# A change to a kernel

A Trainium2 kernel in Tile. Each change is traced through the code before it is run; then its result is given, and at the end why.

## The inputs

From the reference program:

~~~python
D_MODEL = 2048
BATCH = 1
SEQ = 1024
DEPTH = 1
D_MIX = D_MODEL
POOL_WIDTH = D_MIX // 2
N_POOL_GROUPS = 4
POOL_GROUP_WIDTH = POOL_WIDTH // N_POOL_GROUPS
POOL_WINDOWS = (2, 4, 8, 16)
ATTN_WIDTH = D_MIX - POOL_WIDTH
HEAD_DIM = 128
N_HEADS = ATTN_WIDTH // HEAD_DIM
N_KV_HEADS = 2
HEAD_GROUP = N_HEADS // N_KV_HEADS
IDX_HEADS = 16
IDX_DIM = 64
TOPK_MAX = 256
ATTN_BLOCK = 128
N_BUCKETS = 32
MAX_DISTANCE = 128
N_GROUPS = 4
EXPERTS_PER_GROUP = 8
N_EXPERTS = N_GROUPS * EXPERTS_PER_GROUP
TOPK_EXPERTS = 2
D_EXPERT = D_MODEL // 4
MOE_BLOCK = 128
EPS = 1e-6
NEG_INF = -1e30
P_IN = (POOL_WIDTH + N_HEADS * HEAD_DIM + 2 * N_KV_HEADS * HEAD_DIM
        + IDX_HEADS * IDX_DIM + IDX_DIM + IDX_HEADS)
kernel_name = "hybrid_pool_dsa_hmoe_block"
_drawn_inputs = setup_inputs
def setup_inputs(seed: int = 0) -> dict:
    key = jax.random.key(seed)
    ks = jax.random.split(key, 20)
    f32 = jnp.float32
    nrm = lambda k, shape, sc: jax.random.normal(k, shape, f32) * sc
    return {
        "x": nrm(ks[0], (BATCH, SEQ, D_MODEL), 1.0),
        "c": nrm(ks[1], (BATCH, D_MODEL), 1.0),
        "w_ada": nrm(ks[2], (DEPTH, D_MODEL, 6 * D_MODEL), 0.5 * D_MODEL ** -0.5),
        "b_ada": nrm(ks[3], (DEPTH, 6 * D_MODEL), 0.02),
        "g_mix": 1.0 + nrm(ks[4], (DEPTH, D_MODEL), 0.05),
        "w_in": nrm(ks[5], (DEPTH, D_MODEL, P_IN), D_MODEL ** -0.5),
        "w_pool": nrm(ks[6], (DEPTH, N_POOL_GROUPS, POOL_GROUP_WIDTH, POOL_GROUP_WIDTH), POOL_GROUP_WIDTH ** -0.5),
        "pool_scale": 1.0 + nrm(ks[7], (DEPTH, POOL_WIDTH), 0.1),
        "rel_bias": nrm(ks[8], (N_BUCKETS, N_HEADS), 0.5),
        "w_out": nrm(ks[9], (DEPTH, D_MIX, D_MODEL), D_MIX ** -0.5),
        "g_ffn": 1.0 + nrm(ks[10], (DEPTH, D_MODEL), 0.05),
        "w_group": nrm(ks[11], (DEPTH, D_MODEL, N_GROUPS), D_MODEL ** -0.5),
        "b_group": nrm(ks[12], (DEPTH, N_GROUPS), 0.01),
        "w_router": nrm(ks[13], (DEPTH, D_MODEL, N_EXPERTS), D_MODEL ** -0.5),
        "b_router": nrm(ks[14], (DEPTH, N_EXPERTS), 0.01),
        "w_gate": nrm(ks[15], (DEPTH, N_EXPERTS, D_MODEL, D_EXPERT), D_MODEL ** -0.5),
        "w_up": nrm(ks[16], (DEPTH, N_EXPERTS, D_MODEL, D_EXPERT), D_MODEL ** -0.5),
        "w_down": nrm(ks[17], (DEPTH, N_EXPERTS, D_EXPERT, D_MODEL), D_EXPERT ** -0.5),
        "g_final": 1.0 + nrm(ks[18], (D_MODEL,), 0.05),
    }
def setup_inputs(seed=0):
    import zlib
    import numpy as np
    out = dict(_drawn_inputs(seed))
    spreads = {}
    factors = {'g_mix': 3.957, 'rel_bias': 4.409, 'g_ffn': 3.101, 'b_group': 8.0, 'b_router': 8.0}
    for name, (base, spread) in spreads.items():
        noise = np.random.default_rng([zlib.crc32(name.encode()), seed]).standard_normal(out[name].shape)
        drawn = base * np.exp(spread * noise) if base else spread * noise
        out[name] = __import__('jax').numpy.asarray(drawn.astype(out[name].dtype))
    for name, factor in factors.items():
        out[name] = (out[name] * factor).astype(out[name].dtype)
    return out
~~~

## The kernel

This version passes the check below. Parts that the changes do not touch are left out, as marked.

~~~python
import math
from collections import deque
from contextlib import ExitStack
import concourse.bass as bass
import concourse.tile as tile
from concourse import mybir
from concourse._compat import with_exitstack
F32 = mybir.dt.float32
F32R = mybir.dt.float32r
BF16 = mybir.dt.bfloat16
I32 = mybir.dt.int32
AF = mybir.ActivationFunctionType
OP = mybir.AluOpType
AX = mybir.AxisListType
PSUM = bass.MemoryType.PSUM
DRAM = bass.MemoryType.DRAM
P = 128
D = 2048
KT = D // P
S = 1024
HT = 512
NB = S // P
# ... lines 23 to 27 left out
CAP, CAP2, NBIG = 112, 64, 16
NE = 32
# ... lines 30 to 36 left out
def t5_steps():
    out, nxt = [], 1
    for rel in range(16, 129):
        b = int(math.log(rel / 16) / math.log(8) * 16 + 1e-9)
        while nxt <= b and nxt <= 15:
# ... lines 42 to 44 left out
class Later:
# ... lines 46 to 50 left out
    def pump(self, amount):
        self.credit += amount
        while self.q and self.credit > 0:
            c, fn = self.q.popleft()
# ... lines 55 to 58 left out
    def drain(self):
        while self.q:
            self.q.popleft()[1]()
@with_exitstack
def hybrid_block(ctx, tc, x, c, w_ada, b_ada, g_mix, w_in, w_pool, pool_scale, rel_bias, w_out,
# ... lines 64 to 71 left out
    def scratch(name, shape, dt=F32):
        return dram.tile(shape, dt, name=name)
    qT_d = [scratch(f"qT_d{i}", [1024, S]) for i in range(2)]
    yT_d = scratch("yT_d", [1024, S])
    oT_d = scratch("oT_d", [1024, S])
    kT_d = [scratch(f"kT_d{i}", [256, S]) for i in range(2)]
    v_d = [scratch(f"v_d{i}", [S, 256]) for i in range(2)]
# ... lines 79 to 85 stand in the diff
    last = tc.keep_in_program_order
    def mm_ps():
        return psum.tile([P, 512], F32, name="mm", bufs=4)
    def tr_ps():
        return psum.tile([P, 512], F32, name="tr", bufs=4)
    def split(hi, lo, src, pin=None):
        for i in (nc.scalar.copy(hi, src), nc.vector.tensor_sub(lo, src, hi.bitcast(F32))):
            if pin:
                pin(i)
    def mm3(o, a, b, first, final, pin=None):
        i = nc.tensor.matmul(o, a[0], b[0], start=first, stop=False)
        if pin:
            pin(i)
        nc.tensor.matmul(o, a[0], b[1], start=False, stop=False)
        nc.tensor.matmul(o, a[1], b[0], start=False, stop=final)
    ident = cst.tile([P, P], F32, name="ident")
    before = cst.tile([P, P], BF16, name="before")
# ... lines 103 to 106 left out
    pid = cst.tile([P, 1], F32, name="pid")
    nc.gpsimd.iota(pid, pattern=[[0, 1]], base=0, channel_multiplier=1,
                   allow_small_or_imprecise_dtypes=True)
    def rstd(r, ss):
        n = r.shape[-1]
        nc.vector.tensor_scalar(r, ss, 1.0 / D, EPS, op0=OP.mult, op1=OP.add)
# ... lines 113 to 117 left out
        nc.vector.tensor_scalar(z, z, -0.5, 1.5, op0=OP.mult, op1=OP.add)
# ... lines 119 to 131 left out
    with ExitStack() as es:
# ... lines 133 to 135 left out
        for hf in (1, 0):
# ... lines 137 to 142 left out
        wst = es.enter_context(tc.tile_pool(name="wst", bufs=2))
# ... lines 144 to 146 left out
        nc.gpsimd.iota(jp, pattern=[[1, P]], base=0, channel_multiplier=-1)
        nc.vector.tensor_scalar(ident, jp, 0.0, None, op0=OP.is_equal)
        nc.vector.tensor_scalar(before, jp, 0.0, None, op0=OP.is_gt)
        def evt():
            return ev.tile([P, 528], F32, name="ev")
        def load_w(col0, k0, nk, w):
            wt = max(w, P)
            raw = wst.tile([P, nk, wt], F32, name="wraw")
# ... lines 155 to 164 left out
        def fetch():
            if plan:
                key = plan.popleft()
# ... lines 168 to 175 left out
        def tick(rate, at, of, fill, cols=1):
# ... lines 177 to 180 left out
        def col(col0, rate, fill=(), bank=mm_ps, by_half=False, ps=None, width=P, pin=None, t0=0):
            ps = ps or [bank(), bank()]
            fill = list(fill)
# ... lines 184 to 198 left out
        def key(g, fill=()):
# ... lines 200 to 212 left out
        def pool_mix(pl, g, wp, ps, bank):
            w = WIN[g]
            wph, wpl = wp
            us, zs = {}, [None, None]
# ... lines 217 to 223 left out
            def mix(hf, i):
# ... lines 225 to 247 left out
                if hf == 0:
                    cn = sm.tile([P, 16], F32, name="cn")
                    nc.gpsimd.iota(cn, pattern=[[1, 16]], base=1, channel_multiplier=0,
                                   allow_small_or_imprecise_dtypes=True)
# ... lines 252 to 257 left out
        def pair(g, bank, rate=0, fill=(), before=None):
            fill = list(fill)
# ... lines 260 to 277 left out
        def pool_fill(g, wp, ps, pl, bank, at=(1, 8, 11, 14, 22, 26)):
# ... lines 279 to 293 left out
        for t in range(NB):
# ... lines 295 to 306 left out
            for k2 in range(KT // 2):
                pt = tr_ps()
# ... lines 309 to 326 left out
        for hf in range(2):
# ... lines 328 to 338 left out
        def scaled(k_):
# ... lines 340 to 342 left out
            pa = tr_ps()
# ... lines 344 to 424 left out
        ps = pair(3, mm_ps, before=ahead)
# ... lines 426 to 428 left out
        ps = pair(2, tr_ps, fill=f)
# ... lines 430 to 432 left out
        ps = col(C_KI, RATE, f, width=80)
# ... lines 434 to 547 left out
        with e1:
            ix = e1.enter_context(tc.tile_pool(name="ix", bufs=1, reuse_waits="tile"))
# ... lines 550 to 575 left out
            def score(m, ps):
                held = {}
                def stack(a, hf):
                    r0 = a * 64
# ... lines 580 to 607 left out
            for m in range(8):
                fill = score(m, nxt)
# ... lines 610 to 615 left out
            for b in range(NB):
                dg = sc[b][:, b * P:(b + 1) * P]
                nc.gpsimd.affine_select(dg, dg, pattern=[[-1, P]], compare_op=OP.is_ge, fill=NEG,
                                        base=0, channel_multiplier=1)
            topk(range(2, NB), (6, 7))
        with ExitStack() as e1:
# ... lines 622 to 634 left out
            def bucket():
# ... lines 636 to 640 left out
                nc.gpsimd.iota(rl, pattern=[[-1, 384]], base=255, channel_multiplier=0,
                               allow_small_or_imprecise_dtypes=True)
# ... lines 643 to 654 left out
            def value(hf):
# ... lines 656 to 663 left out
                for t in range(0, 4, 2):
# ... lines 665 to 668 left out
                    r0 = hf * HT + t * P
# ... lines 670 to 696 left out
    def pool_of(es, name):
        return es.enter_context(tc.tile_pool(name=name, bufs=1, reuse_waits="tile"))
    wp0 = [pool_of(wo1, f"wo0_{i}") for i in range(4)]
    wp1 = wo1.enter_context(tc.tile_pool(name="wo1", bufs=1, reuse_waits="tile"))
    def out_chunk(k0, n4, pool):
        raw = wp1.tile([P, 2, 512], F32, name="oraw", bufs=2)
# ... lines 703 to 715 left out
    with ExitStack() as es:
        kv = es.enter_context(tc.tile_pool(name="kv", bufs=1, reuse_waits="tile"))
        lg = es.enter_context(tc.tile_pool(name="lg", bufs=1, reuse_waits="tile"))
# ... lines 719 to 737 left out
        def probs(b, g):
# ... lines 739 to 742 left out
            for hh in range(4):
# ... lines 744 to 748 left out
                st = lg.tile([P, 3], F32, name="st", bufs=4)
# ... lines 750 to 771 left out
        def weigh(b, g, pr):
            po = tr_ps()
            for s_ in range(b + 1):
                pt = tr_ps()
                for hh in range(4):
                    nc.tensor.transpose(pt[:, hh * P:(hh + 1) * P], pr[hh][:, s_ * P:(s_ + 1) * P], ident)
                ph = lg.tile([P, 512], F32R, name="pTh", bufs=2)
                pl_ = lg.tile([P, 512], F32R, name="pTl", bufs=2)
                split(ph, pl_, pt)
                gs = slice(g * P, (g + 1) * P)
                mm3(po, tuple(t[:, s_ % 4, gs] for t in vv[s_ // 4]), (ph, pl_), s_ == 0, s_ == b)
            oe = lg.tile([P, 512], F32, name="oe", bufs=2)
            nc.scalar.copy(oe, po)
# ... lines 785 to 787 left out
        def row_load(i):
            r, ns = i // 4, slice(i % 4 * 512, (i % 4 + 1) * 512)
            a = at.tile([P, 512], F32, name="ra", bufs=2)
            nc.sync.dma_start(a, acc_d[r * P:(r + 1) * P, ns])
            accs[i] = a
        def row_sum(i):
            r, n0 = i // 4, i % 4 * 512
            ro = at.tile([P, 512], F32, name="ro")
            nc.sync.dma_start(ro[0:1, :], b_ada[(r + 2) * D + n0:(r + 2) * D + n0 + 512].rearrange("(o n) -> o n", o=1))
            pa = tr_ps()
            last(nc.tensor.matmul(pa[:32, :], ones, accs.pop(i), start=True, stop=True))
            nc.vector.tensor_add(ro[0:1, :], ro[0:1, :], pa[0:1, :])
# ... lines 800 to 803 left out
        for i, (b, g) in enumerate(order):
# ... lines 805 to 824 left out
    def row_bc(t, src):
        last(nc.sync.dma_start(t, bass.AP(tensor=src.tensor, offset=src.offset, ap=[[0, P], [1, src.shape[-1]]])))
    rt = ctx.enter_context(tc.tile_pool(name="rt", bufs=1, side="right", reuse_waits="tile"))
    oh = rt.tile([P, 2, NB, NE], F32, name="oh")
    gt = rt.tile([P, 2, NB], F32, name="gt")
    rk = rt.tile([P, 2, NB], F32, name="rk")
    cnt = rt.tile([P, NE], F32, name="cnt")
# ... lines 832 to 837 stand in the diff
        wp3 = [pool_of(es, f"wo3_{i}") for i in range(4)]
        wo = es.enter_context(tc.tile_pool(name="wo", bufs=1, reuse_waits="tile"))
        gt1 = wo.tile([P, D], F32, name="gt1")
        a2 = wo.tile([P, D], F32, name="a2")
        sh2 = wo.tile([P, D], F32, name="sh2")
        wr = wo.tile([P, KT, 36], F32, name="wr")
        br = wo.tile([P, 36], F32, name="br")
# ... lines 845 to 851 stand in the diff
            return wo.tile([P, 512], F32, name="we", bufs=3)
        def small(name, *shape):
            return wo.tile([P, *shape], F32, name=name, bufs={"ssq": 2, "lg": 2, "m": 4}.get(name, 1))
        def bc(ap, *shape):
            return ap.to_broadcast([P, *shape])
        def mixed(a):
# ... lines 858 to 860 left out
        def mod_rows():
            r1, r2, g2 = [wo.tile([P, D], F32, name="g", bufs=4) for _ in range(3)]
            row_bc(r1, row_d[1])
            row_bc(r2, row_d[2])
            row_bc(g2, g_ffn)
            for c0 in range(0, D, 512):
                cs_ = slice(c0, c0 + 512)
# ... lines 868 to 873 stand in the diff
                nc.tensor.transpose(pt[:, j * P:(j + 1) * P], src[:, j * P:(j + 1) * P], ident)
            hT = wo.tile([P, 4, P], F32, name="h2T", bufs=2)
            nc.scalar.copy(hT, pt.rearrange("p (a b) -> p a b", b=P))
            return hT
        def logits(po, hT, n4):
            for j in range(4):
                nc.tensor.matmul(po, hT[:, j, :], wr[:, n4 * 4 + j, :], start=(j == 0), stop=(j == 3))
        def rows_of(t, src):
            last(nc.sync.dma_start(t, src.rearrange("(k p) -> k p", p=P)))
        def const_logits():
            po = tr_ps()
            for n4 in range(4):
                logits(po[:, n4 * 36:(n4 + 1) * 36], columns(sh2[:, n4 * 512:(n4 + 1) * 512]), n4)
            for n4 in range(4):
                nc.vector.tensor_add(br, br, po[:, n4 * 36:(n4 + 1) * 36])
        def first_max(dst, val, n):
            m, tmp, m2 = small("m", 4), small(f"tmp{n}", 4, n), small("m2", 4)
            nc.vector.tensor_reduce(m, val, axis=AX.X, op=OP.max)
            nc.vector.tensor_tensor(tmp, val, bc(m[:, :, None], 4, n), op=OP.is_equal)
            nc.vector.tensor_tensor(tmp, tmp, bc(nm[:, None, NE - n:], 4, n), op=OP.mult)
# ... lines 894 to 907 stand in the diff
            g4, e32 = lg[:, :, :4], lg[:, :, 4:].rearrange("p t (g e) -> p t g e", g=NG)
            o4 = small("o4", 4, 4)
            mg = first_max(o4, g4, 4)
            ex, sx = small("ex", 4, 4), small("sx", 4)
            nc.vector.tensor_tensor(ex, g4, bc(mg[:, :, None], 4, 4), op=OP.subtract)
            nc.scalar.activation(ex, ex, AF.Exp)
            nc.vector.tensor_scalar(o4, o4, 1.0, -NEG, op0=OP.subtract, op1=OP.mult)
            em = small("em", 4, NE)
            for t in range(4):
                nc.vector.tensor_tensor(em[:, t, :].rearrange("p (g e) -> p g e", g=NG), e32[:, t],
                                        bc(o4[:, t, :, None], NG, 8), op=OP.add)
            m1 = first_max(oh[:, 0, ht, :], em, NE)
            nc.vector.tensor_reduce(sx, ex, axis=AX.X, op=OP.add)
            nc.vector.scalar_tensor_tensor(em, oh[:, 0, ht, :], GONE, em, op0=OP.mult, op1=OP.add)
            m2 = first_max(oh[:, 1, ht, :], em, NE)
# ... lines 923 to 925 left out
            nc.vector.scalar_tensor_tensor(g0, d2, 1.0, sx, op0=OP.add, op1=OP.mult)
            nc.vector.reciprocal(gt[:, 0, ht], g0)
            nc.vector.tensor_mul(gt[:, 1, ht], gt[:, 0, ht], d2)
        def tables(hf):
            ht = slice(hf * 4, hf * 4 + 4)
            ab = abs_[hf]
            nc.vector.tensor_add(ab, oh[:, 0, ht, :], oh[:, 1, ht, :])
            pp = tr_ps()
            for t in range(4):
                seen = [abs_[i // 4][:, i % 4, :] for i in range(hf * 4 + t)]
                for i, v in enumerate(seen):
# ... lines 937 to 943 stand in the diff
                nc.vector.tensor_tensor(scr, pp[:, :P].rearrange("p (t e) -> p t e", e=NE), oh[:, j, ht, :], op=OP.mult)
                nc.vector.tensor_reduce(rk[:, j, ht], scr, axis=AX.X, op=OP.add)
                nc.vector.tensor_tensor(sel[:, j], bc(slot[:, None, :], 4, P), bc(rk[:, j, ht, None], 4, P),
                                        op=OP.is_equal)
# ... lines 948 to 967 stand in the diff
                q = nc.tensor.matmul(pc[:, :NE], onesb, abs_[i // 4][:, i % 4, :], start=(i == 0), stop=(i == NB - 1))
                if i == 0:
                    last(q)
            nc.vector.tensor_copy(cnt, pc[:, :NE])
        def accum(mix, ps, n4, k_from, k_to, mid=None):
            late = 4 if k_to == KT else 0
            for k0 in range(k_from, k_to - late, 2):
# ... lines 975 to 977 left out
                for t in range(4):
                    tt = slice(t * P, (t + 1) * P)
# ... lines 980 to 982 left out
            if late:
                cks = [out_chunk(KT - 4, n4, wp2), out_chunk(KT - 2, n4, wp1)]
                for t in range(4):
                    tt = slice(t * P, (t + 1) * P)
# ... lines 987 to 990 left out
        def load_x(hf, st, n4):
            ns = slice(n4 * 512, (n4 + 1) * 512)
            for t in range(4):
                xc = st["x"][n4, t] = wo.tile([P, 512], F32, name="xc", bufs=8)
                r0 = (hf * 4 + t) * P
                last(nc.sync.dma_start(xc, x[r0:r0 + P, ns]))
        def residual(hf, st, ps, n4):
            ns = slice(n4 * 512, (n4 + 1) * 512)
            for t in range(4):
                fast = nc.vector if hf and n4 == 3 else nc.gpsimd
                r0 = (hf * 4 + t) * P
                e = wot()
                nc.vector.tensor_mul(e, ps[t], gt1[:, ns])
                x1 = st["x"].pop((n4, t))
                fast.tensor_add(x1, x1, e)
                e2_ = wot()
                nc.scalar.activation(e2_, x1, AF.Square, accum_out=st["ssq"][:, t, n4:n4 + 1])
# ... lines 1008 to 1013 stand in the diff
            for t in range(4):
                logits(po[:, t * 36:(t + 1) * 36], columns(st["g"][t][:, n4 * 512:(n4 + 1) * 512]), n4)
            pv = po[:, :144].rearrange("p (t n) -> p t n", n=36)
            if n4 == 0:
                nc.vector.tensor_copy(st["lg"], pv)
            else:
# ... lines 1020 to 1032 stand in the diff
            mix = [load_mix(hf, k, (wp0 + wp3)[k // 2]) for k in range(KT)]
            st = {"x": {}, "g": [None] * 4, "ssq": small("ssq", 4, 4), "lg": small("lg", 4, 36)}
            banks = [[(tr_ps if n4 % 2 else mm_ps)() for _ in range(4)] for n4 in range(2 if hf == 0 else 0)]
            for n4 in range(len(banks)):
                accum(mix, banks[n4], n4, 0, 8)
            for n4 in range(4):
                if n4 < len(banks):
                    ps = banks[n4]
                    accum(mix, ps, n4, 8, KT)
                else:
                    ps = [mm_ps() for _ in range(4)]
                    accum(mix, ps, n4, 0, KT, (lambda: score(st, n4 - 1)) if hf and n4 else None)
                load_x(hf, st, n4)
                if hf == 0 and n4 == 0:
                    row_bc(gt1, row_d[0])
                    mod_rows()
                    for c4 in range(4):
                        for w, cs_ in ((w_group, slice(0, 4)), (w_router, slice(4, 36))):
                            last(nc.sync.dma_start(wr[:, c4 * 4:c4 * 4 + 4, cs_], w[c4 * 512:(c4 + 1) * 512, :]
# ... lines 1052 to 1056 left out
                if n4 >= 2 or hf:
# ... lines 1058 to 1060 left out
                    if hf == 0 and n4 == 2:
                        const_logits()
                        score(st, 0)
                    if n4 and not hf:
                        score(st, n4 - 1)
                residual(hf, st, ps, n4)
            if hf == 0:
                def pend(st=st):
                    score(st, 3)
                    finish(0, st)
            else:
                score(st, 3)
                finish(1, st)
    wo1.close()
    def gather(A, idx, rows=CAP, fill=False):
# ... lines 1076 to 1107 stand in the diff
            yield xT
    def weight_chunks(wg, wu, wd):
        for w in (wg, wu):
            for k0 in range(0, KT, 4):
                yield w[k0 * P:(k0 + 4) * P, :].rearrange("(p k) n -> p k n", k=4)
        for k in range(4):
            yield wd[k * P:(k + 1) * P, :].rearrange("p (a n) -> p a n", n=512)
    def load(A, src):
        raw = A.raw()
# ... lines 1117 to 1122 stand in the diff
            split(hi, lo, raw[:, i:i + 2, :], pin)
            out += [(hi[:, j, :], lo[:, j, :]) for j in range(2)]
            pin = None
        return out
    def hidden(A, chunks, xh, xl, nxt=None):
        pgu = []
        for _ in range(2):
            ps, k = mm_ps(), 0
            for k0 in range(0, KT, 4):
                for w in halves(A, chunks()):
                    mm3(ps, (xh[:, k, :], xl[:, k, :]), w, k == 0, k == KT - 1)
                    k += 1
            pgu.append(ps)
        wd0 = halves(A, chunks())
# ... lines 1137 to 1140 left out
        res = list(nxt())[-1] if nxt else None
        pt = tr_ps()
        for k in range(4):
            nc.tensor.transpose(pt[:, k * P:(k + 1) * P], sg[:, k * P:(k + 1) * P], ident)
        ah, al = A.ah(), A.al()
        split(ah, al, pt.rearrange("p (a b) -> p a b", b=P))
        return ah, al, wd0, res
    def gated(y, py, gate, gt2, n4):
        ns = slice(n4 * 512, (n4 + 1) * 512)
        nc.vector.scalar_tensor_tensor(y[:, ns], py, gate, gt2[:, ns], op0=OP.mult, op1=OP.mult)
    def expert(A, chunks, gt2, cols, gate, nxt=None):
        ah, al, w, res = hidden(A, chunks, *cols, nxt)
        py = [mm_ps() for _ in range(4)]
        for k in range(4):
            if k:
                w = halves(A, chunks(), last if k == 1 else None)
# ... lines 1157 to 1162 left out
    def few(A, chunks, gt2, xT, gate, nxt):
        pf = tr_ps()
        sums = [A.sg(), A.us()]
        sig, aT = A.sig(), A.aT()
        def fold(i):
            for f in range(4):
                nc.tensor.matmul(pf[:, (i * 4 + f) * CAP2:(i * 4 + f + 1) * CAP2], sums[i][:, f * P:(f + 1) * P], folds,
                                 start=True, stop=True)
        for i in range(2):
            ps, k = mm_ps(), 0
            for k0 in range(0, KT, 4):
                raw = chunks()
                for j in range(4):
                    h = k % 2 * CAP2
                    nc.tensor.matmul(ps[h:h + CAP2, :], xT[:, k, :], raw[:, j, :], start=(k < 2), stop=(k >= KT - 2))
                    k += 1
                if i == 1 and k0 == 4:
                    fold(0)
                    nc.scalar.activation(sig, pf[:, :4 * CAP2], AF.Sigmoid)
                    nc.vector.tensor_mul(sig, sig, pf[:, :4 * CAP2])
            nc.scalar.copy(sums[i][:, :256], ps[:, :256])
# ... lines 1184 to 1188 left out
        nc.vector.tensor_mul(aT.rearrange("p a b -> p (a b)"), sig, pf[:, 4 * CAP2:])
        for res in steps:
            pass
        py = [mm_ps() for _ in range(2)]
        for k in range(4):
            raw = chunks()
            for n4 in range(4):
                h = n4 % 2 * CAP2
                nc.tensor.matmul(py[n4 // 2][h:h + CAP2, :], aT[:, k, :], raw[:, n4, :], start=(k == 0), stop=(k == 3))
        y = A.y()
        for n4 in range(4):
            h, ns = slice(n4 % 2 * CAP2, n4 % 2 * CAP2 + CAP2), slice(n4 * 512, (n4 + 1) * 512)
            nc.vector.scalar_tensor_tensor(y[:CAP2, ns], py[n4 // 2][h, :], gate[h], gt2[h, ns], op0=OP.mult, op1=OP.mult)
        return y, res
    def scatter(y, idx, rows=CAP):
        nc.gpsimd.indirect_dma_start(out=ya_d, out_offset=bass.IndirectOffsetOnAxis(ap=idx[:rows], axis=0),
                                     in_=y[:rows], in_offset=None, compute_op=OP.add,
                                     bounds_check=S - 1, oob_is_err=False)
    class Tiles:
        def __init__(self, x, raws, bufs):
            self.x, self.raws, self.bufs, self.n, self.h = x, raws, bufs, 0, 0
            self.m = self.halves = None
        def xg(self):
# ... lines 1212 to 1217 stand in the diff
            return self.x.tile([P, 4, P], F32R, name="ah")
        def aT(self):
            return self.x.tile([P, 4, CAP2], F32, name="aT", tag="ah")
        def al(self):
            return self.m.tile([P, 4, P], F32R, name="al")
        def sig(self):
            return self.m.tile([P, 4 * CAP2], F32, name="sig", tag="al")
        def xh(self):
            return self.m.tile([P, KT, P], F32R, name="xh")
        def xT(self):
            return self.m.tile([P, KT, CAP2], F32, name="xT", tag="xh")
        def xl(self):
            return self.m.tile([P, KT, P], F32R, name="xl")
        def y(self):
            return self.m.tile([P, D], F32, name="y", bufs=self.bufs)
        def raw(self):
            self.n += 1
            pool, bufs = self.raws[(self.n - 1) % len(self.raws)]
            return pool.tile([P, 4, 512], F32, name="raw", bufs=bufs)
        def hilo(self):
            self.h += 1
            pool, bufs = self.halves[(self.h - 1) % len(self.halves)]
# ... lines 1240 to 1252 stand in the diff
    mx = pool_of(mo_, "mx")
    mh = pool_of(mo_, "mh")
    r47 = [pool_of(mo_, f"raw{i}") for i in range(4, 8)]
    mg = pool_of(mo_, "mg")
    A = Tiles(mx, [(p_, 1) for p_ in r03 + r47 + [mx]], 2)
    gt2 = mg.tile([P, D], F32, name="gt2")
    spread(gt2, gt2r)
    def weights_of(r):
        if r == 0:
            return weight_chunks(w_gate[0], w_up[0], w_down[0])
        e = nc.values_load(ordi[0:1, r:r + 1], engines=[mybir.EngineType.SP], min_val=0, max_val=NE - 1)
        return weight_chunks(*[w[bass.ds(e, 1)].rearrange("o a b -> (o a) b") for w in (w_gate, w_up, w_down)])
    seq = [0, NBIG, NBIG + 1]
    for r in range(1, NBIG - 1):
        seq += [r, r + NBIG + 1]
    seq.append(NBIG - 1)
    assert sorted(seq) == list(range(NE))
# ... lines 1270 to 1278 stand in the diff
    NOV = 24
# ... lines 1280 to 1291 stand in the diff
        flag = ov.tile([NE, NE], BF16, name="flag")
        cap = ov.tile([P, NE], F32, name="cap")
        nc.vector.scalar_tensor_tensor(key, cnt, float(-NE), kb, op0=OP.mult, op1=OP.add)
        nc.vector.scalar_tensor_tensor(own, key[:NE], 1.0, ident[:NE, :NE], op0=OP.mult, op1=OP.mult,
                                       accum_out=place[:, 0:1])
        nc.vector.tensor_scalar(own, key[:NE], place[:, 0:1], 0.0, op0=OP.is_gt, op1=OP.add, accum_out=place[:, 1:2])
        nc.vector.tensor_scalar(place[:, 2:3], place[:, 1:2], float(NBIG), None, op0=OP.is_ge)
# ... lines 1299 to 1322 stand in the diff
        oj = ov.tile([P, NOV], F32, name="oj")
        oi = ov.tile([P, NOV], I32, name="oi")
        nc.gpsimd.iota(od, pattern=[[1, NOV]], base=0, channel_multiplier=0, allow_small_or_imprecise_dtypes=True)
        nov = nc.values_load(ni[0:1, 0:1], min_val=0, max_val=NOV - 1)
        with tc.For_i(0, nov, 1) as it:
            with ExitStack() as e2:
# ... lines 1329 to 1334 stand in the diff
                nc.vector.tensor_tensor(le, le, nb[:, None, :].to_broadcast([P, NOV, NE]), op=OP.mult)
                nc.vector.tensor_reduce(oj, le, axis=AX.X, op=OP.add)
                nc.vector.tensor_sub(oj, od, oj)
                nc.vector.tensor_scalar(oi, oe_, float(NE - 1), None, op0=OP.min)
                ej = lp.tile([P, 3], F32, name="ej")
                nc.vector.tensor_copy(ej[:, 0:1], oe_[:, bass.ds(it, 1)])
                nc.vector.tensor_copy(ej[:, 2:3], oj[:, bass.ds(it, 1)])
                ex_ = nc.values_load(oi[0:1, bass.ds(it, 1)], engines=[mybir.EngineType.SP], min_val=0,
                                     max_val=NE - 1)
                oh1 = lp.tile([P, NE], F32, name="oh1")
# ... lines 1345 to 1351 stand in the diff
                        scr = lp.tile([P, NE], F32, name="oscr")
                        mm_ = lp.tile([P, 2], F32, name="omm")
                        nc.vector.scalar_tensor_tensor(scr, oh1, 1.0, oh[:, j, t, :], op0=OP.mult, op1=OP.mult,
                                                       accum_out=mm_[:, 0:1])
                        nc.vector.tensor_sub(mm_[:, 1:2], rk[:, j, t:t + 1], ej[:, 1:2])
                        sel = lp.tile([P, P], F32, name="osel")
                        nc.vector.tensor_scalar(sel, slot, mm_[:, 1:2], mm_[:, 0:1], op0=OP.is_equal, op1=OP.mult)
# ... lines 1359 to 1376 stand in the diff
                scatter(y, ix)
    m = pool_of(mo_, "mo")
# ... lines 1379 to 1396 stand in the diff
        return early.popleft() if early else load(A, next(srcs))
    def gather_of(i):
        return gather(A, pidx[:, seq[i]:seq[i] + 1], CAP if seq[i] < NBIG else CAP2, i == 1)
# ... lines 1400 to 1406 stand in the diff
        y, cols = (expert if big else few)(A, chunks, gt2, cols, pgat[:, r:r + 1], nxt)
        scatter(y, pidx[:, r:r + 1], CAP if big else CAP2)
    r_last = seq[-1]
    ah, al, w, _ = hidden(A, chunks, *cols)
    ids, pick = A.xg()[:, :S], A.xg().bitcast(F32R)[:, :S]
    sid = m.tile([P, 1], F32, name="sid")
    nc.gpsimd.iota(ids, pattern=[[1, S]], base=0, channel_multiplier=0, allow_small_or_imprecise_dtypes=True)
    nc.vector.tensor_copy(sid, pidx[:, r_last:r_last + 1])
    nc.vector.tensor_scalar(pick, ids, sid, None, op0=OP.is_equal)
    wd = [chunks() for _ in range(3)]
    xts = []
    for t in range(NB):
        xts.append(A.raw().rearrange("p a n -> p (a n)"))
        nc.sync.dma_start(xts[t], ya_d[t * P:(t + 1) * P, :])
    ss = m.tile([P, NB, 4], F32, name="ss")
    rr = m.tile([P, NB, 4], F32, name="rr")
    ys = []
    py = [mm_ps() for _ in range(4)]
    for k in range(4):
        if k:
            w = halves(A, wd[k - 1], last if k == 1 else None)
        for n4 in range(4):
            mm3(py[n4], (ah[:, k, :], al[:, k, :]), w[n4], k == 0, k == 3)
    gf = A.xg()
# ... lines 1431 to 1438 left out
    def add_rows(t, n4):
        ns = slice(n4 * 512, (n4 + 1) * 512)
        pz = (mm_ps if n4 > 1 else tr_ps)()
        for i, v in enumerate(ys[n4]):
            nc.tensor.matmul(pz, pick[:CAP, t * P:(t + 1) * P], v[:CAP], start=(i == 0), stop=(i == 1))
        last(nc.vector.tensor_add(xts[t][:, ns], xts[t][:, ns], pz))
        nc.scalar.activation(A.sg(), xts[t][:, ns], AF.Square, accum_out=ss[:, t, n4:n4 + 1])
    def norm_steps(t):
# ... lines 1447 to 1449 left out
        for _ in range(1):
            yield
        last(nc.vector.tensor_reduce(v, ss[:, t, :], axis=AX.X, op=OP.add))
        yield
        last(nc.vector.tensor_scalar(v, v, 1.0 / D, EPS, op0=OP.mult, op1=OP.add))
        nc.scalar.sqrt(y_, v)
        yield
        yield
        last(nc.vector.reciprocal(y_, y_))
        yield
        last(nc.vector.scalar_tensor_tensor(z, y_, y_, v, op0=OP.mult, op1=OP.mult))
# ... lines 1461 to 1502 left out
~~~

## The check

Each version is built for the chip and then run in the instruction-level simulator with its race detector on. The run must end, and the outputs must be finite and agree with the reference within bounds. A version can fail by a data race, a semaphore race, a deadlock, NaN or inf, wrong values, a read of memory that it has not written, or a refusal by the build. The simulator fills memory that was never written with NaN and refuses most reads of bytes that still belong to an earlier tile. Tile gives a tile its slot at its first write; tiles of one tag take their slots in the order in which the code first writes them, while other ready work may be reordered; a deadlock over slots is found when the kernel is built. The race detector takes semaphore waits and drains, with what follows from them, as order. Queue order serves between TensorE's matmuls and transposes, except in the row-tile case below; on another engine it does not order a compute instruction's write after an earlier compute instruction's read, whatever the distance. It also counts as data races, when nothing orders them, two engines on one PSUM bank and 32-partition quadrant, reads included; two matmuls from different row tiles of one tiling mode into one bank and quadrant; and two Pool instructions in which different Q7 cores both read or both write the same 16 partitions, the cores being counted from each operand's start partition. A wait on an engine's compute instruction covers its earlier compute instructions. Most reads of SBUF or PSUM bytes last written under another tensor's name are refused, padding included.

## Change 1, to the kernel above

~~~diff
--- before.py
+++ after.py
@@ -79,7 +79,7 @@
     tb_d = scratch("tb_d", [NH, P * 384])
     row_d = scratch("row_d", [4, D])
     acc_d = scratch("acc_d", [4 * P, D])
-    h2_d = scratch("h2_d", [S, D])
+    h2_d = scratch("h2_d", [S + 1, D])
     ya_d = scratch("ya_d", [S, D])
     cst = ctx.enter_context(tc.tile_pool(name="cst", bufs=1))
     psum = ctx.enter_context(tc.tile_pool(name="psum", bufs=1, space=PSUM))
@@ -832,6 +832,10 @@
     sidx = rt.tile([P, NE], I32, name="sidx")
     sidf = rt.tile([P, NE], F32, name="sidf")
     sgat = rt.tile([P, NE], F32, name="sgat")
+    srs = rt.tile([P, NE], F32, name="srs")
+    rtok = rt.tile([P, NB], F32, name="rtok")
+    shift_in = rt.tile([P, 1], F32, name="shift_in")
+    nc.vector.tensor_scalar(shift_in, pid, 0.0, None, op0=OP.is_equal)
     gt2r, gfr = [rt.tile([KT, P], F32, name=n) for n in ("gt2r", "gfr")]
     with ExitStack() as es:
         wp2 = pool_of(es, "wo2")
@@ -845,7 +849,7 @@
         nm = wo.tile([P, NE], F32, name="nm")
         slot = wo.tile([P, P], F32, name="slot")
         tokn = wo.tile([P, NB], F32, name="tokn")
-        nc.gpsimd.iota(slot, pattern=[[1, P]], base=0, channel_multiplier=0, allow_small_or_imprecise_dtypes=True)
+        nc.gpsimd.iota(slot, pattern=[[1, P]], base=-1, channel_multiplier=0, allow_small_or_imprecise_dtypes=True)
         nc.gpsimd.iota(nm, pattern=[[-1, NE]], base=NE, channel_multiplier=0, allow_small_or_imprecise_dtypes=True)
         nc.gpsimd.iota(tokn, pattern=[[P, NB]], base=-S, channel_multiplier=1, allow_small_or_imprecise_dtypes=True)
         def wot():
@@ -868,6 +872,7 @@
                 nc.gpsimd.tensor_copy(tiled(sh2[:, cs_]), mixed(r1[:, cs_]))
                 nc.vector.scalar_tensor_tensor(tiled(a2[:, cs_]), mixed(r2[:, cs_]), 1.0, mixed(g2[:, cs_]), op0=OP.add,
                                                op1=OP.mult)
+            nc.sync.dma_start(h2_d[S:S + 1, :], sh2[0:1, :])
         def columns(src):
             pt = tr_ps()
             for j in range(4):
@@ -894,14 +899,14 @@
             nc.vector.tensor_reduce(m2, tmp, axis=AX.X, op=OP.max)
             nc.vector.tensor_tensor(dst, tmp, bc(m2[:, :, None], 4, n), op=OP.is_equal)
             return m
-        tb0 = wo.tile([P, 96], F32, name="tb0")
+        tb0 = wo.tile([P, P], F32, name="tb0")
         abs_ = [wo.tile([P, 4, NE], BF16, name=f"ab{hf}") for hf in range(2)]
         def router(hf, st):
             ht = slice(hf * 4, hf * 4 + 4)
             ss, r = small("ss", 4), small("r", 4)
             nc.vector.tensor_reduce(ss, st["ssq"], axis=AX.X, op=OP.add)
             rstd(r, ss)
-            st["r"] = r
+            nc.gpsimd.tensor_copy(rtok[:, ht], r)
             lg = st["lg"]
             nc.vector.tensor_tensor(lg, lg, bc(r[:, :, None], 4, 36), op=OP.mult)
             nc.vector.tensor_tensor(lg, lg, bc(br[:, None, :], 4, 36), op=OP.add)
@@ -937,7 +942,7 @@
                     nc.tensor.matmul(pp[:, t * NE:(t + 1) * NE], onesb, v, start=(i == 0), stop=False)
                 nc.tensor.matmul(pp[:, t * NE:(t + 1) * NE], before, ab[:, t, :], start=not seen, stop=True)
             sel = wo.tile([P, 2, 4, P], F32, name="sel")
-            rv = [wo.tile([P, 512], F32, name="rv", tag="xc", bufs=8)[:, :384].rearrange("p (t a e) -> p t a e", t=4, a=3)
+            rv = [wo.tile([P, 512], F32, name="rv", tag="xc", bufs=8).rearrange("p (t a e) -> p t a e", t=4, a=4)
                   for _ in range(2)]
             for j in range(2):
                 scr = small("scr", 4, NE)
@@ -948,20 +953,22 @@
                 nc.vector.tensor_tensor(rv[j][:, :, 0, :], oh[:, j, ht, :], bc(tokn[:, ht, None], 4, NE), op=OP.mult)
                 nc.vector.tensor_tensor(rv[j][:, :, 1, :], oh[:, j, ht, :], bc(gt[:, j, ht, None], 4, NE), op=OP.mult)
                 nc.scalar.copy(rv[j][:, :, 2, :], oh[:, j, ht, :])
+                nc.gpsimd.tensor_tensor(rv[j][:, :, 3, :], oh[:, j, ht, :], bc(rtok[:, ht, None], 4, NE), op=OP.mult)
             pa = tr_ps()
             for i in range(8):
                 j, t = i // 4, i % 4
-                nc.tensor.matmul(pa[:, :96], sel[:, j, t, :], rv[j][:, t].rearrange("p a b -> p (a b)"),
+                nc.tensor.matmul(pa[:, :P], sel[:, j, t, :], rv[j][:, t].rearrange("p a b -> p (a b)"),
                                  start=(i == 0), stop=(i == 7))
             if hf == 0:
-                nc.vector.tensor_copy(tb0, pa[:, :96])
+                nc.vector.tensor_copy(tb0, pa[:, :P])
                 return
             dmp = small("dmp", NE)
-            nc.vector.tensor_add(tb0, tb0, pa[:, :96])
-            nc.vector.tensor_scalar(dmp, tb0[:, 64:], -1.0, 1.0, op0=OP.mult, op1=OP.add)
+            nc.vector.tensor_add(tb0, tb0, pa[:, :P])
+            nc.vector.tensor_scalar(dmp, tb0[:, 64:96], -1.0, 1.0, op0=OP.mult, op1=OP.add)
             nc.vector.tensor_scalar(dmp, dmp, pid, float(S), op0=OP.mult, op1=OP.add)
             nc.vector.tensor_add(sidf, dmp, tb0[:, :32])
             nc.vector.tensor_copy(sidx, sidf)
+            nc.vector.tensor_copy(srs, tb0[:, 96:])
             nc.vector.tensor_copy(sgat, tb0[:, 32:64])
             pc = tr_ps()
             for i in range(NB):
@@ -1008,6 +1015,7 @@
                 if n4 == 0:
                     st["g"][t] = wo.tile([P, D], F32, name="g", bufs=4)
                 fast.tensor_mul(tiled(st["g"][t][:, ns]), mixed(x1), tiled(a2[:, ns]))
+                nc.sync.dma_start(h2_d[r0:r0 + P, ns], st["g"][t][:, ns])
                 nc.sync.dma_start(ya_d[r0:r0 + P, ns], x1)
         def score(st, n4):
             po = tr_ps()
@@ -1020,13 +1028,6 @@
                 nc.vector.tensor_add(st["lg"], st["lg"], pv)
         def finish(hf, st):
             router(hf, st)
-            for t in range(4):
-                g = st["g"][t]
-                nc.scalar.mul(g, g, st["r"][:, t:t + 1])
-                for ns, eng in ((slice(0, 512), nc.vector), (slice(512, D), nc.gpsimd)):
-                    eng.tensor_add(g[:, ns], g[:, ns], sh2[:, ns])
-                r0 = (hf * 4 + t) * P
-                nc.sync.dma_start(h2_d[r0:r0 + P, :], g)
             tables(hf)
         pend = None
         for hf in range(2):
@@ -1076,32 +1077,37 @@
         xg = A.xg()
         if fill:
             nc.gpsimd.memset(xg, 0.0)
+            nc.sync.dma_start(xg[0:1, :], h2_d[S:S + 1, :])
         nc.gpsimd.indirect_dma_start(out=xg[:rows], out_offset=None, in_=h2_d,
                                      in_offset=bass.IndirectOffsetOnAxis(ap=idx[:rows], axis=0),
                                      bounds_check=S - 1, oob_is_err=False)
         return xg
-    def columns_in_steps(A, xg, pin=None):
-        xh, xl = A.xh(), A.xl()
+    def scale_of(A, col, n=P):
+        r = A.scale()
+        nc.vector.tensor_scalar(r[:, :n], ident[:, :n], col, shift_in, op0=OP.mult, op1=OP.add)
+        return r[:, :n]
+    def columns_in_steps(A, xg, col, pin=None):
+        xh, xl, r = A.xh(), A.xl(), scale_of(A, col)
         for k4 in range(4):
             pt = tr_ps()
             for j in range(4):
                 k = k4 * 4 + j
-                i = nc.tensor.transpose(pt[:, j * P:(j + 1) * P], xg[:, k * P:(k + 1) * P], ident)
+                i = nc.tensor.matmul(pt[:, j * P:(j + 1) * P], xg[:, k * P:(k + 1) * P], r, start=True, stop=True)
                 if pin and k == 0:
                     pin(i)
             ks = slice(k4 * 4, k4 * 4 + 4)
             split(xh[:, ks, :], xl[:, ks, :], pt.rearrange("p (a b) -> p a b", b=P))
             yield xh, xl
-    def columns_of(A, xg):
-        return list(columns_in_steps(A, xg))[-1]
-    def few_columns_in_steps(A, xg, pin=None):
-        xT = A.xT()
+    def columns_of(A, xg, col):
+        return list(columns_in_steps(A, xg, col))[-1]
+    def few_columns_in_steps(A, xg, col, pin=None):
+        xT, r = A.xT(), scale_of(A, col, CAP2)
         for k8 in range(2):
             pt = tr_ps()
             for j in range(8):
                 k = k8 * 8 + j
-                i = nc.tensor.transpose(pt[:, j * CAP2:(j + 1) * CAP2], xg[:CAP2, k * P:(k + 1) * P],
-                                        ident[:CAP2, :CAP2])
+                i = nc.tensor.matmul(pt[:, j * CAP2:(j + 1) * CAP2], xg[:CAP2, k * P:(k + 1) * P], r[:CAP2, :], start=True,
+                                     stop=True)
                 if pin and k == 0:
                     pin(i)
             nc.scalar.copy(xT[:, k8 * 8:k8 * 8 + 8, :], pt.rearrange("p (a b) -> p a b", b=CAP2))
@@ -1117,6 +1123,8 @@
         nc.sync.dma_start(raw, src)
         return raw
     def halves(A, raw, pin=None):
+        if isinstance(raw, list):
+            return raw
         out = []
         for i in (0, 2):
             hi, lo = A.hilo()
@@ -1212,6 +1220,8 @@
             return self.x.tile([P, D], F32, name="xg", bufs=self.bufs)
         def sg(self):
             return self.x.tile([P, DE], F32, name="sg")
+        def scale(self):
+            return self.x.tile([P, P], F32, name="scale")
         def us(self):
             return self.m.tile([P, DE], F32, name="us")
         def ah(self):
@@ -1240,13 +1250,11 @@
             return [pool.tile([P, 2, 512], F32R, name=n, bufs=bufs) for n in ("hi", "lo")]
     def spread(dst, row):
         for c4 in range(4):
-            ps = tr_ps()
+            ps = mm_ps()
             for j in range(4):
-                i = nc.tensor.matmul(ps[:, j * P:(j + 1) * P],
-                                     ident[:KT, c4 * 4 + j:c4 * 4 + j + 1].to_broadcast([KT, P]), row,
-                                     start=True, stop=True)
-                if c4 + j == 0:
-                    last(i)
+                nc.tensor.matmul(ps[:, j * P:(j + 1) * P],
+                                 ident[:KT, c4 * 4 + j:c4 * 4 + j + 1].to_broadcast([KT, P]), row,
+                                 start=True, stop=True)
             nc.scalar.copy(dst[:, c4 * 512:(c4 + 1) * 512], ps)
     mo_ = ctx.enter_context(ExitStack())
     r03 = [pool_of(mo_, f"raw{i}") for i in range(4)]
@@ -1270,9 +1278,12 @@
     srcs = (c_ for r in seq for c_ in weights_of(r))
     early = deque(load(A, next(srcs)) for _ in range(9))
     x0 = gather(A, sidx[:, 0:1], fill=True)
+    A.halves = [(mh, 2), (mh, 2)]
+    early[0] = halves(A, early[0])
     ordi = mg.tile([1, NE], I32, name="ordi")
     pidx = mg.tile([P, NE], I32, name="pidx")
     pgat = mg.tile([P, NE], F32, name="pgat")
+    prs = mg.tile([P, NE], F32, name="prs")
     folds = mg.tile([P, CAP2], F32, name="folds")
     moved = mg.tile([NE, NE], F32, name="moved")
     nc.gpsimd.tensor_add(folds, ident[:, :CAP2], ident[:, CAP2:])
@@ -1280,12 +1291,12 @@
     with ExitStack() as es:
         ov = pool_of(es, "ov")
         slot = ov.tile([P, P], F32, name="slot")
-        nc.gpsimd.iota(slot, pattern=[[1, P]], base=0, channel_multiplier=0, allow_small_or_imprecise_dtypes=True)
+        nc.gpsimd.iota(slot, pattern=[[1, P]], base=-1, channel_multiplier=0, allow_small_or_imprecise_dtypes=True)
         ei = ov.tile([P, NE], F32, name="ei")
         kb = ov.tile([P, NE], F32, name="kb")
         nc.gpsimd.iota(ei, pattern=[[1, NE]], base=0, channel_multiplier=0, allow_small_or_imprecise_dtypes=True)
         nc.gpsimd.iota(kb, pattern=[[-1, NE]], base=NE - 1, channel_multiplier=0, allow_small_or_imprecise_dtypes=True)
-        nc.gpsimd.memset(kb[:, 0:1], float(2 * S * NE))
+        nc.vector.memset(kb[:, 0:1], float(2 * S * NE))
         key = ov.tile([P, NE], F32, name="key")
         own = ov.tile([NE, NE], F32, name="own")
         place = ov.tile([NE, 3], F32, name="place")
@@ -1299,24 +1310,21 @@
         nc.vector.tensor_scalar(flag, ident[:NE, :NE], place[:, 2:3], None, op0=OP.mult)
         pk = tr_ps()
         last(nc.tensor.matmul(pk[:, :NE], onesb[:NE, :], flag, start=True, stop=True))
-        nc.vector.tensor_scalar(cap, pk[:, :NE], float(CAP2 - CAP), float(CAP), op0=OP.mult, op1=OP.add)
+        nc.vector.tensor_scalar(cap, pk[:, :NE], float(CAP2 - CAP), float(CAP - 1), op0=OP.mult, op1=OP.add)
         nc.vector.tensor_scalar(moved, ei[:NE], place[:, 1:2], None, op0=OP.is_equal)
         over = ov.tile([P, NE], F32, name="over")
         nc.vector.tensor_sub(over, cnt, cap)
+        NJ = -(-(S - CAP2) // (CAP - 1)) + 1
+        thr = ov.tile([P, NJ], F32, name="thr")
+        nc.gpsimd.iota(thr, pattern=[[CAP - 1, NJ]], base=0, channel_multiplier=0, allow_small_or_imprecise_dtypes=True)
+        past = ov.tile([P, NE, NJ], F32, name="past")
+        nf = ov.tile([P, 1], F32, name="nf")
+        ni = ov.tile([P, 1], I32, name="ni")
+        nc.vector.tensor_tensor(past, over[:, :, None].to_broadcast([P, NE, NJ]),
+                                thr[:, None, :].to_broadcast([P, NE, NJ]), op=OP.is_gt)
+        nc.vector.tensor_reduce(nf, past.rearrange("p e j -> p (e j)"), axis=AX.X, op=OP.add)
+        nc.vector.tensor_copy(ni, nf)
         nb = ov.tile([P, NE], F32, name="nb")
-        nc.vector.tensor_scalar(nb, over, 0.0, None, op0=OP.is_gt)
-        for j in range(1, -(-(S - CAP2) // CAP)):
-            nc.vector.scalar_tensor_tensor(nb, over, float(j * CAP), nb, op0=OP.is_gt, op1=OP.add)
-        ce = nb
-        d = 1
-        while d < NE:
-            c2 = ov.tile([P, NE], F32, name=f"ce{d}")
-            nc.vector.tensor_copy(c2[:, :d], ce[:, :d])
-            nc.vector.tensor_add(c2[:, d:], ce[:, d:], ce[:, :NE - d])
-            ce = c2
-            d *= 2
-        ni = ov.tile([P, 1], I32, name="ni")
-        nc.vector.tensor_copy(ni, ce[:, NE - 1:NE])
         le = ov.tile([P, NOV, NE], F32, name="le")
         od = ov.tile([P, NOV], F32, name="od")
         oe_ = ov.tile([P, NOV], F32, name="oe")
@@ -1329,6 +1337,15 @@
                 lp = e2.enter_context(tc.tile_pool(name="lp", bufs=1))
                 B = Tiles(lp, [(lp, 1)], 1)
                 B.m, B.halves = lp, [(lp, 1)]
+                nc.vector.tensor_reduce(nb, past, axis=AX.X, op=OP.add)
+                ce = nb
+                d = 1
+                while d < NE:
+                    c2 = lp.tile([P, NE], F32, name=f"ce{d}")
+                    nc.vector.tensor_copy(c2[:, :d], ce[:, :d])
+                    nc.vector.tensor_add(c2[:, d:], ce[:, d:], ce[:, :NE - d])
+                    ce = c2
+                    d *= 2
                 nc.vector.tensor_tensor(le, ce[:, None, :].to_broadcast([P, NOV, NE]),
                                         od[:, :, None].to_broadcast([P, NOV, NE]), op=OP.is_le)
                 nc.vector.tensor_reduce(oe_, le, axis=AX.X, op=OP.add)
@@ -1345,7 +1362,7 @@
                 scr = lp.tile([P, NE], F32, name="oscr")
                 nc.vector.tensor_scalar(oh1, ei, ej[:, 0:1], None, op0=OP.is_equal)
                 nc.vector.scalar_tensor_tensor(scr, oh1, 1.0, cap, op0=OP.mult, op1=OP.mult, accum_out=ej[:, 1:2])
-                nc.vector.scalar_tensor_tensor(ej[:, 1:2], ej[:, 2:3], float(CAP), ej[:, 1:2], op0=OP.mult, op1=OP.add)
+                nc.vector.scalar_tensor_tensor(ej[:, 1:2], ej[:, 2:3], float(CAP - 1), ej[:, 1:2], op0=OP.mult, op1=OP.add)
                 pt_ = tr_ps()
                 for t in range(NB):
                     for j in range(2):
@@ -1359,18 +1376,20 @@
                         rv = lp.tile([P, 4], F32, name="orv")
                         nc.vector.tensor_scalar(rv[:, 0:1], pid, float(t * P - S), None, op0=OP.add)
                         nc.vector.tensor_copy(rv[:, 1:2], gt[:, j, t:t + 1])
-                        nc.vector.memset(rv[:, 2:4], 1.0)
+                        nc.vector.memset(rv[:, 2:3], 1.0)
+                        nc.vector.tensor_copy(rv[:, 3:4], rtok[:, t:t + 1])
                         nc.tensor.matmul(pt_[:, :4], sel, rv, start=(t == 0 and j == 0),
                                          stop=(t == NB - 1 and j == 1))
-                od_ = lp.tile([P, 4], F32, name="odm")
+                od_ = lp.tile([P, 5], F32, name="odm")
                 ix = lp.tile([P, 1], I32, name="oix")
                 nc.vector.tensor_copy(od_[:, 1:2], pt_[:, 1:2])
                 nc.vector.tensor_scalar(od_[:, 2:3], pt_[:, 2:3], -1.0, 1.0, op0=OP.mult, op1=OP.add)
                 nc.vector.tensor_scalar(od_[:, 3:4], od_[:, 2:3], pid, float(S), op0=OP.mult, op1=OP.add)
                 nc.vector.tensor_add(ix, od_[:, 3:4], pt_[:, 0:1])
+                nc.vector.tensor_copy(od_[:, 4:5], pt_[:, 3:4])
                 g2_ = lp.tile([P, D], F32, name="og2")
                 row_bc(g2_, row_d[3])
-                cols = columns_of(B, gather(B, ix, fill=True))
+                cols = columns_of(B, gather(B, ix, fill=True), od_[:, 4:5])
                 parts = iter(list(weight_chunks(*[w[bass.ds(ex_, 1)].rearrange("o a b -> (o a) b")
                                                   for w in (w_gate, w_up, w_down)])))
                 y, _ = expert(B, lambda: load(B, next(parts)), g2_, cols, od_[:, 1:2])
@@ -1379,18 +1398,19 @@
     A.m, A.halves = m, [(mh, 2), (mh, 2), (m, 2), (m, 2)]
     A.raws += [(m, 4)] * 4
     early.extend(load(A, next(srcs)) for _ in range(3))
-    cols = columns_of(A, x0)
-    flip = A.us()[:NE, :2 * P].rearrange("e (a p) -> e a p", p=P)
+    cols = columns_of(A, x0, srs[:, 0:1])
+    flip = A.us()[:NE, :3 * P].rearrange("e (a p) -> e a p", p=P)
     pt = tr_ps()
-    for i, t in enumerate((sidf, sgat)):
+    for i, t in enumerate((sidf, sgat, srs)):
         nc.tensor.transpose(pt[:NE, i * P:(i + 1) * P], t, ident)
-    nc.scalar.copy(flip, pt[:NE, :2 * P].rearrange("e (a p) -> e a p", p=P))
+    nc.scalar.copy(flip, pt[:NE, :3 * P].rearrange("e (a p) -> e a p", p=P))
     pm = tr_ps()
-    for i in range(2):
+    for i in range(3):
         nc.tensor.matmul(pm[:, i * NE:(i + 1) * NE], flip[:, i, :], moved, start=True, stop=True)
-    nc.tensor.matmul(pm[:NE, 2 * NE:3 * NE], pid[:NE, 0:1].to_broadcast([NE, NE]), moved, start=True, stop=True)
-    nc.vector.tensor_copy(ordi, pm[0:1, 2 * NE:3 * NE])
+    nc.tensor.matmul(pm[:NE, 3 * NE:4 * NE], pid[:NE, 0:1].to_broadcast([NE, NE]), moved, start=True, stop=True)
+    nc.vector.tensor_copy(ordi, pm[0:1, 3 * NE:4 * NE])
     nc.vector.tensor_copy(pidx, pm[:, :NE])
+    nc.vector.tensor_copy(prs, pm[:, 2 * NE:3 * NE])
     nc.vector.tensor_copy(pgat, pm[:, NE:2 * NE])
     nc.vector.tensor_copy(pgat[CAP2:, NBIG:], pm[:CAP2, NE + NBIG:2 * NE])
     def chunks():
@@ -1400,7 +1420,8 @@
     xgs = deque([gather_of(1)])
     for i in range(NE - 1):
         def nxt(i=i):
-            yield from (columns_in_steps if seq[i + 1] < NBIG else few_columns_in_steps)(A, xgs.popleft(), last)
+            yield from (columns_in_steps if seq[i + 1] < NBIG else few_columns_in_steps)(
+                A, xgs.popleft(), prs[:, seq[i + 1]:seq[i + 1] + 1], last)
             if i + 2 < NE:
                 xgs.append(gather_of(i + 2))
         big, r = seq[i] < NBIG, seq[i]
~~~

### Trace

1. Hunks in order.
- `h2_d` gains row 1024.
- `rt` gains `srs`, `rtok`, `shift_in`.
- The `wo` `slot` iota starts at -1.
- `mod_rows` stores `sh2[0:1]` to `h2_d[S]`.
- `tb0` becomes 128 wide, and `router` copies `r` to `rtok`.
- `rv` gets a fourth plane, `pa` becomes 128 columns, and `srs` is copied out.
- `residual` stores unscaled g to `h2_d`; `finish` loses scale, shift and store.
- `gather` loads row 0 on fill. `scale_of` is new, and the transposes become matmuls by it.
- `halves` accepts a list; `Tiles.scale` is new in `mx`; `spread` uses `mm` banks with no pin.
- `early[0]` is split early, and `prs` is new.
- The overflow `slot`, `cap`, `past`, `thr`, `nf`, `nb` and `ce` change; the loop uses CAP-1, `rv` column 3 and `od_` column 4.
- `flip`/`pm` carry three tables, and `nxt` passes a `prs` column.

2. Algebra. The old row was g·r + sh2. The new product is out[c,m] = Σp xg[p,c]·R[p,m], with R = ident·col + shift_in. For m=5, R[5,5]=r5 and R[0,5]=1, giving g5·r5 + xg[0,c]. This needs xg row 0 to be sh2 and slot 0 to hold no token. For m=0, R[0,0]=col0+1, which is 1 when col0=0.

3. Is slot 0 empty? `slot` holds -1..126 and `rk` is a count of at least 0, so no rank equals -1. Row 0 of `tb0` is 0, `dmp`=1, then 1·0+1024, so `sidx[0]`=1024. With `bounds_check=S - 1` the gather and scatter skip it. Gate and scale there are 0. Rank 0 lands in partition 1. Row 0 is free.

4. Does row 0 stay sh2? `xg` has two slots. `x0` is gathered with `fill=True`, and `gather_of(1)` fills because `i == 1`. Each fill runs memset, then the row DMA, then the indirect write; these overlap in one tile, so Tile orders them. Gathers 2, 3, up to 31 alternate slots under the same name and skip row 0, since `pidx` row 0 is 1024 for every expert. Rows 112..127 hold zeros from the fill, so R times them is finite. `ids` and `pick` take those slots only after the columns of the gathers that held them are consumed. In the loop, B has one buffer and fills every trip.

5. Who writes `h2_d`? Rows 0..1023 come from `residual`, in 512-column parts after `fast.tensor_mul`. Row 1024 comes from `sh2`, written just before by Pool in the same `tiled` layout as g. Both precede the gather, whose `in_=h2_d` covers the tensor. Removed from `finish` are the readers of `st["r"]`; no printed reader remains. `score` reads unscaled g both before and after the change, and `lg` is multiplied by `r` in `router`, so the logits are unchanged.

6. Table shapes. `rv` is 4·4·32=512 elements, the full tile. Planes 0..3 are written by Vector, Vector, Scalar and Pool. The Pool operands are all SBUF and start at partition 0. `pa[:, :P]` takes 512 bytes of a bank. `tb0[:, 64:96]` is the hit plane and `tb0[:, 96:]` is 32 wide, matching `srs`. `rtok[:, ht]` is filled by `router(hf)` before `tables(hf)`.

7. Capacities. A big expert has rows 1..111, so 111 tokens; a small one has rows 1..63, so 63. `cap` = flag·(64-112)+111, giving 111 or 63. Overflow block j starts at cap + 111·j, and `slot`-1 maps its ranks 0..110 to rows 1..111. Rows 112 and up are neither gathered nor scattered.

8. Block count. NJ = ceil(960/111)+1 = 10, with thresholds 0..999. The largest `over` is 961, needing 9 blocks, which thresholds 0..888 count. Can the total pass 23? The worst mix puts 16 big experts at 112 (1792) and 4 small at 64 (256): 20 blocks. Concentrating everything on two experts gives 18. That fits NOV=24. `nf` sums the same flags that `nb` sums per expert, so the trip count and the prefix agree.

9. Loop body. `nb` belongs to `ov` and is first written inside the loop, before `ce = nb` reads it. The doubling d=1,2,4,8,16 writes both parts of each `c2`. The last read of `nb` is the multiply into `le`. The next trip's write comes after the back-edge barrier.

10. `scale_of` legality. Both pointer scalars are fp32 [P,1] in SBUF. For the few path, `r[:CAP2, :]` is 64×64 against `xg[:CAP2, ...]`, so K=64, the output is 128×64, and eight outputs fill 512 columns. Each matmul in a bank is its own start/stop group; `start` clears bits and not data, and nothing accumulates afterwards. All of them use the same row tile. The single `scale` slot is released by the previous call's matmuls, which depend on nothing later.

11. `early[0]` as a list. `hilo` runs twice (h=1,2), both in `mh` with bufs 2, so both slots are held until expert 0. The loop takes its halves from `lp`. After `A.halves` is extended, h=3 goes to index 2, which is in `m`. `chunks()` pops the list first, and `hidden` passes it to `halves`, which returns four pairs. No slot is needed twice.

12. `spread` on `mm`. For `gt2` the last residual banks drain independently. At the end `gf` may be spread while the four `py` are live. That call site is left out. On the printed lines a PE wait for a bank would be met by the `gated` reads, which do not need `gf`.

13. Three tables. `flip` is 384 of 512 columns. `pm` uses columns 0-31, 32-63, 64-95, and 96-127 for the order. `ordi` reads 96-127, `prs` 64-95, and `pgat` 32-63. The small gate copy reads `pm[:CAP2, 48:64]`, still the gate plane.

14. Space at the MoE peak, per partition in bytes.
- `raw0..7`: 65536.
- `mx`: 16384+2048+512+2048+8192=29184.
- `mh`: 16384.
- `mg`: 8192+5·128+256=9088.
- `mo`: 2048+2048+8192+8192+16384+16384+32768+about 290=86306.
- `rt`: about 3904.
- Visible `cst`: about 1200.

The sum is about 211600 against about 208 KiB. The growth is about 830 and some 1.2 KB is left. Some small tiles are on left-out lines, so this is tight and not fully decidable. The overflow phase needs less: `lp` about 64 KiB plus `ov` about 6 KiB, under `mo`'s 84 KiB.

15. Numbers. The fp32 product with one scale and a unit weight on sh2 keeps fp32-level accuracy, and `split` follows as before. Unused rows become sh2; they are finite, with gate 0, and their scatter is skipped.

16. Weighing. No printed line yields a fault. The riskiest new access is the inherited row 0 of reused `xg` slots; it is closed by both slots being filled through `i == 1` and by index 1024 failing `bounds_check=S - 1`. The residual risks are SBUF space and the unseen `gf` spread. The forecast is that the version passes.

Verdict before the run: it passes the check (chance of passing: 80 in 100).

### Result

The version read memory that it had not written, or went out of bounds.

~~~text
RuntimeError: Attempt to read data for sbuf tensor xg_16199 (id: 3127) accessed memory that's potentially conflicting with
  - xg_15809 (line 1220, id: 3061)
~~~

## Trying a fix

The message refuses a read of `xg_16199` where bytes conflict with `xg_15809`, the tensor allocated at line 1220, `Tiles.xg`. Both names likely share one slot, two gathers apart. The older one is filled on all 128 partitions by `memset`; the newer is not. A big expert's gather writes only `xg[:rows]`, rows 0 to 111, but `columns_in_steps` reads `xg[:, ...]`, so rows 112 to 127 still belong to the older tensor. The line that set it off is likely the new matmul: the kernel before read those rows only by `transpose` and passed. A repair can keep the contraction off those rows. Cutting both operands to `:CAP` does so for every caller, with no refill; the few path already stops at `CAP2`, the rows its gather names.

~~~diff
--- before.py
+++ after.py
@@ -1093,5 +1093,5 @@
             for j in range(4):
                 k = k4 * 4 + j
-                i = nc.tensor.matmul(pt[:, j * P:(j + 1) * P], xg[:, k * P:(k + 1) * P], r, start=True, stop=True)
+                i = nc.tensor.matmul(pt[:, j * P:(j + 1) * P], xg[:CAP, k * P:(k + 1) * P], r[:CAP, :], start=True, stop=True)
                 if pin and k == 0:
                     pin(i)
~~~

The product now contracts over 112 rows, all named by the gather. All 128 output columns are still written: columns 112 to 127 become row 0, finite and never scattered. No tile, space or count changes, and `pick[:CAP]` already multiplies over 112 rows. The risk is row 0, which an unfilled gather skips: if it is refused as well, the same message returns. Earlier few-path reads skip it too and likely passed, so a pass is more likely than not. Chance of passing: 66 in 100.

The patched version gave wrong values.

~~~text
output 0 (1, 1024, 2048): relative error 3.564e-01 (under 2e-2 is asked for); farthest at (0, 775, 1261): 8.618680000305176 for -3.1486096382141113
~~~

### A second try, on top of the first

The refused read is gone, so the first fault is cured and another that it hid now shows: wrong values, relative error 3.564e-01. Both `slot` tables now begin at -1. In `tables` ranks are at least 0, so entry 0 matches nothing. The overflow loop subtracts the block start `ej[:, 1:2]`, 111 or 63 at first and 111 more per block. The expert's token just before the start then gives `mm_[:, 1:2]` = -1, and `osel` puts it in row 0. Its real index makes `gather` overwrite `sh2` there, so `shift_in` adds that token's row to every column, and its own output is scattered a second time. The `base=-1` line under `ov` set this off. Row 0 must match no difference. Only this table meets negative ones, so its entry 0 is replaced.

~~~diff
--- before.py
+++ after.py
@@ -1293,4 +1293,5 @@
         slot = ov.tile([P, P], F32, name="slot")
         nc.gpsimd.iota(slot, pattern=[[1, P]], base=-1, channel_multiplier=0, allow_small_or_imprecise_dtypes=True)
+        nc.vector.memset(slot[:, 0:1], float(-2 * S))
         ei = ov.tile([P, NE], F32, name="ei")
         kb = ov.tile([P, NE], F32, name="kb")
~~~

The lowest difference is minus a block start, about -1100, so -2048 never matches. Row 0 then gets index 1024, gate 0 and scale 0, and `sh2` stays in place; differences 0 to 110 still reach rows 1 to 111. The patch adds one small write, which Tile orders after the iota, and no space. A further value fault on left-out lines remains possible, but this one explains a large error whenever overflow blocks run. Chance of passing: 88 in 100.

The patched version passed the check.

The run confirms that both faults are gone; it was not run on a chip. The first try only quiets the check, since the values stay the same, while the second cures a real fault and adds no needless order. Nothing of the change is given up. "its own output is scattered a second time" is inexact: row 0 got that token's row times its scale plus 1, without sh2. "about -1100" is -999.

## Why change 1 failed

The first deciding rule is the check's ownership rule. `transpose` read the same 128 rows before the change and passed; likely the simulator checks it differently. By the code a chip would compute the same values with or without `xg[:CAP, ...]`: the stale rows hold zeros, since no later gather in either slot passes row 111, and `shift_in` puts sh2 into columns 112 to 127 either way. Only the checker objects to this read.

The second is a rule of the arithmetic: a row kept free by an unmatched table entry stays free only if no compared difference takes that value. With `base=0` the entries were never negative, so the token before a block matched nothing. With -1 every overflow block met a match, and a chip would compute those wrong values too.

The trace in hindsight. Step 4 went wrong. It says "Rows 112..127 hold zeros from the fill, so R times them is finite". The value is right, but it assumed that a fill under an earlier `xg` name serves later names in that slot. `CAP if seq[i] < NBIG else CAP2, i == 1` against the full `xg[:, ...]` operand showed the gap. Step 10 checked the few path's rows (`:CAP2`) but never the big path's.

Step 3 proved row 0 free only in `tables`, where ranks start at 0. Step 7 gave the overflow blocks ranks 0 to 110 and did not ask what a rank one below the block's start does. The patch for it changes only the loop's table, and it turned wrong values into a pass, so the loop ran on these inputs.

Step 8 is also false. `key` uses `float(-NE)` and the place counts larger keys, so apart from expert 0, which always takes place 0, the busiest experts get the 63-token cap. Sixteen of them at 64 tokens use 1024 and give 16 blocks; the remaining 1024 assignments allow 9 more steps of 111. That makes 25, above `max_val=NOV - 1` = 23, where step 8 found 20. The base kernel has the same sign and also reaches 25 (1040, then 9 steps of 112). The patched version keeps this limit; its run passed without reaching such a case as far as the result shows.

Step 16 is therefore false where it says "No printed line yields a fault": the full `xg[:, ...]` operand and the `base=-1` table under `ov` are both printed.

To carry over. When a transpose of a partly written, rotating tile becomes an ordinary matmul, compare the operand's partition range with the rows written under that tile's own name. Zeros left under an earlier name keep the values right but do not satisfy the ownership check. When a compare table is shifted to free a row, find the full range of what is compared with it at each use, negative differences included.
